# A change to a kernel

A Trainium2 kernel in Tile. Each change is traced through the code before it is run; then its result is given, and at the end why.

## The inputs

From the reference program:

~~~python
D_MODEL = 1024
BATCH = 1
SEQ = 1024
DEPTH = 2
D_MIX = D_MODEL
A_WIDTH = D_MIX // 2
A_GROUPS = 8
A_GDIM = A_WIDTH // A_GROUPS
CHUNK = 128
B_HEADS = 8
HEAD_DIM = (D_MIX - A_WIDTH) // B_HEADS
B_WIDTH = B_HEADS * HEAD_DIM
IDX_HEADS = 8
IDX_DIM = HEAD_DIM
TOPK_MAX = 256
Q_BLOCK = 128
ROPE_THETA = 10000.0
LN_EPS = 1e-5
ALPHA = (2.0 * DEPTH) ** 0.25
BETA = (8.0 * DEPTH) ** -0.25
SPLITS = (A_WIDTH, A_WIDTH, A_WIDTH, B_WIDTH, HEAD_DIM, HEAD_DIM, B_WIDTH,
          IDX_HEADS * IDX_DIM, IDX_DIM, IDX_HEADS)
D_IN = sum(SPLITS)
SPLIT_POINTS = tuple(int(p) for p in np.cumsum(SPLITS)[:-1])
DEPTH_2 = 1
N_HEADS = 8
N_KV_HEADS = 2
HEAD_DIM_2 = 64
GQA_GROUP = N_HEADS // N_KV_HEADS
ATTN_DIM = N_HEADS * HEAD_DIM_2
KV_DIM = N_KV_HEADS * HEAD_DIM_2
WINDOW = 128
ATTN_BLOCK = 128
ROT_DIM = HEAD_DIM_2 // 4
ROPE_THETA_2 = 500000.0
CONV_DIM = D_MODEL // 2
CONV_WIDTH = 3
PROJ_WIDTH = sum(SPLIT_SIZES)
N_GROUPS = 4
EXPERTS_PER_GROUP = 8
TOP_K = 2
def setup_inputs(seed=0):
    out = dict(first_inputs(seed))
    for name, value in second_inputs(seed + 1).items():
        if name != "x":
            out[name + "_2"] = value
    return out
def setup_inputs(seed=0):
    import zlib
    import numpy as np
    out = dict(_drawn_inputs(seed))
    spreads = {}
    factors = {'v_norm_g': 4.411,
     'v_norm_b': 4.388,
     'b_spatial': 3.148,
     'q_norm_g_2': 8.0,
     'k_norm_g_2': 8.0,
     'attn_sink_2': 8.0,
     'conv_b_2': 3.174,
     'b_router_group_2': 2.817,
     'b_router_expert_2': 6.383}
    for name, (base, spread) in spreads.items():
        noise = np.random.default_rng([zlib.crc32(name.encode()), seed]).standard_normal(out[name].shape)
        drawn = base * np.exp(spread * noise) if base else spread * noise
        out[name] = __import__('jax').numpy.asarray(drawn.astype(out[name].dtype))
    for name, factor in factors.items():
        out[name] = (out[name] * factor).astype(out[name].dtype)
    return out
~~~

## The kernel

This version passes the check below. Parts that the changes do not touch are left out, as marked.

~~~python
import math
from contextlib import ExitStack
import numpy as np
import concourse.bass as bass
import concourse.tile as tile
from concourse import mybir
from concourse._compat import with_exitstack
FT = mybir.dt.float32
FR = mybir.dt.float32r
BF = mybir.dt.bfloat16
I32 = mybir.dt.int32
I16 = mybir.dt.int16
U32 = mybir.dt.uint32
U16 = mybir.dt.uint16
F16 = mybir.dt.float16
AF = mybir.ActivationFunctionType
OP = mybir.AluOpType
AX = mybir.AxisListType
DVE = mybir.EngineType.DVE
SP = mybir.EngineType.SP
S = 1024
D = 1024
NT = 8
ALPHA = (2.0 * 2) ** 0.25
BIG = 1e30
SL = 96
NE = 32
# ... lines 28 to 32 left out
def tile_hybrid(ctx, tc, I, out):
    nc = tc.nc
    V, A, G, T = nc.vector, nc.scalar, nc.gpsimd, nc.tensor
    const = ctx.enter_context(tc.tile_pool(name="const", bufs=1))
    keep = ctx.enter_context(tc.tile_pool(name="keep", bufs=1))
    stage = ctx.enter_context(tc.tile_pool(name="stage", bufs=2))
    small = ctx.enter_context(tc.tile_pool(name="small", bufs=3))
    banks = {}
    psum2 = ctx.enter_context(tc.tile_pool(name="psum2", bufs=2, space=PSUM))
    def bank_plan(big, half, sm, tr, sc=0):
# ... lines 43 to 60 left out
    mhalf = const.tile([128, 16], FT, name="mhalf")
    V.memset(mhalf, -0.5)
    X = keep.tile([128, NT, 2, 512], FT, name="X")
# ... lines 64 to 83 left out
    def split(hi, lo, src, which="pool", sub=None):
# ... lines 85 to 90 left out
        return (sub or V).tensor_tensor(lo, src, hi.bitcast(FT), op=OP.subtract)
# ... lines 92 to 100 left out
    def wstage_(loads, k0, mul):
# ... lines 102 to 107 left out
        for src, w in loads:
# ... lines 109 to 114 left out
        hi = stage.tile([128, 2, 256], FR, name="whi", bufs=2)
        lo = stage.tile([128, 2, 256], FR, name="wlo", bufs=2)
# ... lines 117 to 143 left out
    def step(q):
# ... lines 145 to 150 left out
        ns, cost = ns if isinstance(ns, tuple) else (ns, 0.0)
# ... lines 152 to 186 left out
    def dense_nat(n, KT, lhs, tiles, evac, bgt=1300.0):
        nb = (len(tiles) + 3) // 4
        ps = [bank([128, 4, 256], "big") for _ in range(nb)]
        for k0 in range(0, KT, 2):
            hi, lo = wnext()
# ... lines 192 to 202 left out
    def dense_T(KT, rhs, evac, bgt=1300.0):
        ps = [bank([128, 1024], "big") for _ in range(2)]
        for k0 in range(0, KT, 2):
            hi, lo = wnext()
            for f in range(2):
                for kk in range(2):
                    k = k0 + kk
                    for h in range(2):
                        c = slice(h * 512, (h + 1) * 512)
                        mm3(ps[f][:, c], hi[:, kk, f * 128:(f + 1) * 128], lo[:, kk, f * 128:(f + 1) * 128],
# ... lines 213 to 217 left out
    def dense_T1(KT, rhs, evac, bgt=1300.0):
        ps = [None, None]
        for k0 in range(0, KT, 4):
            hi, lo = wnext()
            hi, lo = (x.rearrange("p a b -> p (a b)").rearrange("p (k c) -> p k c", c=128) for x in (hi, lo))
            for h in range(2):
                c = slice(h * 512, (h + 1) * 512)
                if k0 == 0:
                    ps[h] = bank([128, 512], "half")
                for kk in range(4):
                    k = k0 + kk
                    mm3(ps[h], hi[:, kk], lo[:, kk], rhs(k, 0)[:, c], rhs(k, 1)[:, c], start=(k == 0),
# ... lines 230 to 233 left out
    def load_row(dst, src, n):
        nc.sync.dma_start(dst, rows_of(src, n))
    def rms_tile(x, dst, g, scr):
        ss = small.tile([128, 1], FT, name="ss", bufs=8)
        A.activation(scr, x, AF.Square, accum_out=ss)
        ms = small.tile([128, 1], FT, name="ms", bufs=8)
        V.tensor_scalar(ms, ss, 1.0 / D, None, op0=OP.mult)
# ... lines 241 to 264 left out
    small1 = b1.enter_context(tc.tile_pool(name="small1", bufs=3))
    rows = b1.enter_context(tc.tile_pool(name="rows", bufs=1))
    big = b1.enter_context(tc.tile_pool(name="big1", bufs=2))
    att = b1.enter_context(tc.tile_pool(name="att", bufs=1))
    tmp = b1.enter_context(tc.tile_pool(name="tmp", bufs=2))
    xs = [dram.tile([S, D], FT, name=f"xs{i}") for i in range(2)]
    cosT = rows.tile([128, NT, 32], FT, name="cosT")
    sinT = rows.tile([128, NT, 32], FT, name="sinT")
    def rope_tables(after):
        posi = small1.tile([128, NT], I32, name="posi", bufs=1)
        d = nc.sync.dma_start(posi, bass.AP(tensor=I["positions"].tensor, offset=I["positions"].offset,
                                        ap=[[1, 128], [128, NT]]), allow_slow_non_contiguous=True)
        follow(d, after.ins.name, "not beside the first modulation rows")
        posf = small1.tile([128, NT], FT, name="posf", bufs=1)
        V.tensor_copy(posf, posi)
        invf = small1.tile([128, 32], FT, name="invf", bufs=1)
        load_row(invf, I["c_invf"], 32)
        w_ = [tmp.tile([128, NT, 64], FT, name="ang", tag="s2") for _ in range(2)]
        ang, kk, r = w_[0][:, :, 0:32], w_[1][:, :, 0:32], w_[1][:, :, 32:64]
# ... lines 284 to 287 left out
        for which, q in ((sinT, 0.0), (cosT, 0.25)):
            V.tensor_scalar(kk, ang, 1.0 / (2 * math.pi), q, op0=OP.mult, op1=OP.add)
            V.tensor_scalar(kk, kk, MAGIC, None, op0=OP.add)
            V.tensor_scalar(kk, kk, MAGIC, None, op0=OP.subtract)
# ... lines 292 to 297 left out
    cb = rows.tile([128, NT], FT, name="cb")
    def silu_c(c8):
        cc = bank([128, NT], "sm")
        T.transpose(cc, c8, ident[0:NT, 0:NT])
        th = small1.tile([128, NT], FT, name="cct", bufs=1)
        A.activation(th, cc, AF.Tanh, scale=0.5)
        V.scalar_tensor_tensor(th, th, 1.0, cc, op0=OP.add, op1=OP.mult)
        V.tensor_scalar(cb, th, 0.5, None, op0=OP.mult)
    def row4(name):
        return tmp.tile([128, D], FT, name=name, tag="w4", bufs=4)
    FP = ((1, 1), (1, 1), (1, 1), (1, 1))
# ... lines 309 to 315 stand in the diff
        cols = tmp.tile([128, 2, 2, 8], FT, name="cols", tag="s2")
        bcol, mcol = cols[:, 0], cols[:, 1]
        V.tensor_copy(bcol.rearrange("p a c -> p (a c)"), pb)
        V.tensor_scalar(bcol[:, 1, :], bcol[:, 1, :], 1.0, None, op0=OP.add)
        def products(c, n, e):
            accs = {}
            w_ = 128 * n
# ... lines 323 to 329 stand in the diff
                    raw = tmp.tile([128, kn, w_], FT, name="adaw", **FB[fb[0] % len(FB)])
                    fb[0] += 1
                    nc.sync.dma_start(raw, I["w_ada"][0, k0 * 128:(k0 + kn) * 128, c0:c0 + w_]
                                      .rearrange("(k p) c -> p k c", p=128))
                    for kk in range(kn):
                        k = k0 + kk
                        r, m = raw[:, kk, :], cb[:, k:k + 1]
                        if e[part] == "m":
                            T.matmul(pr, m, r, start=k == 0, stop=k == 7)
                        elif k == 0:
                            V.tensor_scalar(acc, r, m, None, op0=OP.mult)
                        else:
                            V.scalar_tensor_tensor(acc, r, m, acc, op0=OP.mult, op1=OP.add)
                if e[part] == "m":
                    A.activation(acc[0:1], pr, AF.Copy)
            return c, n, e, accs
        def use(c, n, e, accs):
            pm = bank([128, 2, n], "sm")
            for part in (1, 0):
                for cc in range(n):
                    np_ = 1 if e[part] == "m" else 128
                    T.matmul(pm[:, part, cc:cc + 1], accs[part][0:np_, cc * 128:(cc + 1) * 128], onesf[0:np_],
                             start=(part, cc) == (1, 0), stop=True, skip_group_check=True)
            r = V.tensor_tensor(mcol[:, :, c:c + n], pm, bcol[:, :, c:c + n], op=OP.add)
            for cc in range(c, c + n):
                for b in range(2):
                    ps = bank([128, 4, 128], "tr")
                    for j in range(4):
# ... lines 358 to 364 stand in the diff
                        A.activation(y, pv, AF.Identity, scale=mcol[:, 1, cc:cc + 1], bias=mcol[:, 0, cc:cc + 1])
                    else:
                        V.tensor_scalar(y, pv, mcol[:, 1, cc:cc + 1], mcol[:, 0, cc:cc + 1], op0=OP.mult, op1=OP.add)
                    (G if FP[cc // 2][b] else V).tensor_tensor(hT[1][:, cc, ts], y, hT[0][:, cc, ts].bitcast(FT), op=OP.subtract)
            return r
        last = None
        for grp in GRP:
            accs = products(*grp)
            if last:
                use(*last)
            last = accs
        return use(*last)
    FY = ((0, 1), (0, 1), (0, 1), (0, 0))
    GRP = ((0, 2, "vv"), (2, 2, "vv"), (4, 2, "vv"), (6, 2, "vv"))
    modd = dram.tile([6, D], FT, name="modd")
    ADA, SG1, SG2, SG3 = 650.0, 1400.0, 700.0, 700.0
# ... lines 381 to 389 stand in the diff
                                      .rearrange("(k p) c -> p k c", p=128))
                follow(d, after.ins.name, "not beside the first products")
                for kk in range(2):
                    if k + kk == 0:
                        V.tensor_scalar(acc, raw[:, 0, :], cb[:, 0:1], None, op0=OP.mult)
                    else:
                        V.scalar_tensor_tensor(acc, raw[:, kk, :], cb[:, k + kk:k + kk + 1], acc, op0=OP.mult, op1=OP.add)
                    yield ADA, ADC
            yield 1500.0
            ps = bank([128, 512], "sm")
            T.matmul(ps[0:1], onesf, acc, start=True, stop=True)
            yield 1500.0
            V.scalar_tensor_tensor(bt, ps[0:1], add, bt, op0=OP.add, op1=OP.add)
            if part == 2:
                V.tensor_scalar(bt, bt, 0.5 / ALPHA, None, op0=OP.mult)
            r = 3 * l + part
            nc.sync.dma_start(modd[r:r + 1, h * 512:(h + 1) * 512], bt)
            yield 100.0
    def mod_row(dst, l, part):
        load_row(dst, modd[3 * l + part], D)
    def run(g):
        for _ in g:
            pass
    def norm(dst, x, eps=1e-5):
        mv = stats(x, D)
        rs = small1.tile([128, 1], FT, name="rs", bufs=8)
        rsqrt(rs, mv[:, 1:2], eps, 1)
        nb = small1.tile([128, 1], FT, name="nb", bufs=8)
        V.scalar_tensor_tensor(nb, mv[:, 0:1], -1.0, rs, op0=OP.mult, op1=OP.mult)
        A.activation(dst, x, AF.Identity, scale=rs[:, 0:1], bias=nb[:, 0:1])
# ... lines 420 to 424 left out
        e.tensor_tensor(y, y, add, op=OP.add)
    def to_T(src, t, hi, lo, n, half=None):
        for b in range(n // 4) if half is None else (half,):
            ps = bank([128, 4, 128], "tr")
            for j in range(4):
                T.transpose(ps[:, j, :], src[:, (b * 4 + j) * 128:(b * 4 + j + 1) * 128], ident)
            d = (slice(None), slice(b * 4, b * 4 + 4), slice(t * 128, (t + 1) * 128))
            A.activation(hi[d], ps, AF.Copy)
            V.tensor_tensor(lo[d], ps, hi[d].bitcast(FT), op=OP.subtract)
    def rope(dst, src, t, H, eng):
        if t is None:
# ... lines 436 to 441 left out
        eng.tensor_tensor(tb[:, :, a], src[:, :, b], sw, op=OP.mult)
        eng.tensor_tensor(tb[:, :, b], src[:, :, a], sw, op=OP.mult)
        for c in (a, b):
            eng.tensor_tensor(dst[:, :, c], src[:, :, c], cw, op=OP.mult)
        eng.tensor_tensor(dst[:, :, a], dst[:, :, a], tb[:, :, a], op=OP.subtract)
        eng.tensor_tensor(dst[:, :, b], dst[:, :, b], tb[:, :, b], op=OP.add)
    def stack_T(hh, ll, src):
        for b in range(2):
            ps = bank([128, 4, 128], "tr")
            for j in range(4):
                T.transpose(ps[:, j, :], src[:, b * 4 + j, :, :].rearrange("p a d -> p (a d)"), ident)
# ... lines 453 to 455 left out
            V.tensor_tensor(ll[:, d], pv, hh[:, d].bitcast(FT), op=OP.subtract)
    def heads_T(src, pool, bufs):
        ps = bank([128, 4, 128], "tr")
        for j in range(4):
            T.transpose(ps[:, j, :], src[:, j * 128:(j + 1) * 128], ident)
        r = []
        for g in range(2):
            q = pool.tile([128, 4, 128], FR, name=f"qT{g}", tag="qT", bufs=bufs)
            hi, lo = slice(64 * g, 64 * g + 64), slice(64 - 64 * g, 128 - 64 * g)
            A.activation(q[hi], ps[hi], AF.Copy)
            V.tensor_tensor(q[lo], ps[hi], q[hi].bitcast(FT), op=OP.subtract)
# ... lines 467 to 470 left out
    cbias = att.tile([128, 256], BF, name="cbias")
    def causal_bias():
        z = tmp.tile([128, 256], FT, name="s2")
        G.memset(z, 0.0)
        G.affine_select(cbias, z, pattern=[[-1, 256]], compare_op=OP.is_ge, fill=-BIG, base=128,
                        channel_multiplier=1)
    def layer(l, xin, hT=None):
        if hT is None:
            hT = [big.tile([128, 8, S], FR, name="s32") for _ in range(2)]
# ... lines 480 to 482 left out
        sfp = X[:, :, 1, 0:224]
# ... lines 484 to 489 left out
        kst = [att.tile([128, S], FR, name=f"kst{i}") for i in range(2)]
        kist = [tmp.tile([128, S], FR, name=f"kist{i}", tag="k4", bufs=2) for i in range(2)]
        for c0, c1, st in ((152, 352, kist), (0, 224, kst)):
            kr = X[:, :, 1, c1:c1 + 128].rearrange("p t (a d) -> p t a d", a=2)
# ... lines 494 to 496 left out
        vst = att.tile([128, NT, 128], FR, name="vst")
        A.activation(vst[:, :, 0:64], sfp[:, :, 64:128], AF.Copy)
        V.tensor_tensor(vst[:, :, 64:128], sfp[:, :, 64:128], vst[:, :, 0:64].bitcast(FT), op=OP.subtract)
        widx = att.tile([128, NT, 8], FT, name="widx")
        V.tensor_scalar(widx, sfp[:, :, 216:224], 8 ** -0.5, None, op0=OP.mult)
        Z = att.tile([128, 6, 512], FT, name="Z")
        def ev_qi(c):
            def f(t, ps):
                A.activation(Z[:, t - 2:t, c * 256:(c + 1) * 256], ps, AF.Copy)
# ... lines 506 to 517 stand in the diff
        def select(i):
            z = i % 2
            n = 128 * (i + 1)
            npart, w_ = parts(n)
            qf = Z[:, i - 2, :]
            qv = qf.rearrange("p (h d) -> p h d", d=64)
            rope(qv, qv, i, 8, G)
            yield 0.0, True, 4500.0, 0.0
            sc = tmp.tile([128, n], FT, name="s4")
            qT = heads_T(qf, tmp, 4)
            headed.add(i)
            yield 1200.0, True, 0.0, 0.0
            for g in range(2):
                for j in range(4):
                    h = 2 * j + g
                    for p in range(npart):
                        ps = bank([128, 512], "sm")
# ... lines 535 to 541 stand in the diff
                            V.tensor_scalar(d, rel[:, :w_], widx[:, i, h:h + 1], None, op0=OP.mult)
                        else:
# ... lines 544 to 601 stand in the diff
            thr = small1.tile([128, 1], I32, name=f"thr{z}", bufs=1)
            V.tensor_scalar(thr, cand, 65536.0, None, op0=OP.mult)
            V.tensor_tensor(thr, thr, ci, op=OP.bitwise_or)
            thr = thr.bitcast(FT)
            cnt = small1.tile([128, 1], FT, name=f"cnt{z}")
# ... lines 607 to 624 stand in the diff
            T.matmul(pf[0:1, a:b], ones, fl[:, a:b], start=True, stop=True)
            f1 = small1.tile([1, 1], FT, name="f1", bufs=1)
            V.tensor_reduce(f1, pf[0:1, a:b], axis=AX.X, op=OP.add)
            fi = small1.tile([1, 1], I32, name="fi", bufs=1)
            V.tensor_scalar(fi, f1, 0.5, None, op0=OP.is_ge)
# ... lines 630 to 655 stand in the diff
        now[0] = dve[0] = 0.0
        streams.extend([stream(x), 0.0, False] for x in ((2, 4, 6), (3, 5, 7)))
        def ev_c(sl, c, scale=1.0):
            def f(t, ps):
                A.activation(X[:, t:t + 2, sl, c * 256:(c + 1) * 256], ps, AF.Copy, scale=scale)
            return f
        for c in range(2):
            dense_nat(256, 8, lhs, range(NT), ev_c(0, c))
        def sgu():
# ... lines 665 to 667 left out
            wmh = tmp.tile([128, 8, 128], FR, name="wmh", tag="w4", bufs=4)
            wml = tmp.tile([128, 8, 128], FR, name="wml", tag="w4", bufs=4)
            ws = tmp.tile([128, 8, 128], FT, name="ws", tag="w4", bufs=4)
            nc.sync.dma_start(ws, I["w_spatial"][l].rearrange("g t s -> t g s"))
            G.affine_select(ws, ws, pattern=[[0, 8], [-1, 128]], compare_op=OP.is_ge, fill=0.0, base=0,
                            channel_multiplier=1)
            bs = small1.tile([128, 8], FT, name="bs", bufs=1)
            nc.sync.dma_start(bs, I["b_spatial"][l].rearrange("g t -> t g"), allow_slow_non_contiguous=True)
            mvs = small1.tile([128, NT, 2], FT, name="mvs", bufs=1)
            for t in range(NT):
                st = small1.tile([128, 6], FT, name="bst1")
                V.bn_stats(st, X[:, t, 0, :])
                V.bn_aggr(mvs[:, t, :], st)
                yield 700.0, 650.0
            rsv = small1.tile([128, NT], FT, name="rsv", bufs=1)
            rsqrt(rsv, mvs[:, :, 1], 1e-5, NT)
            nbv = small1.tile([128, NT], FT, name="nbv", bufs=1)
            V.scalar_tensor_tensor(nbv, mvs[:, :, 0], -1.0, rsv, op0=OP.mult, op1=OP.mult)
            for t in range(NT):
                xv = X[:, t, 0, :]
                A.activation(xv, xv, AF.Identity, scale=rsv[:, t:t + 1], bias=nbv[:, t:t + 1])
                G.tensor_tensor(xv, xv, vg[:, 0, :], op=OP.mult)
                G.tensor_tensor(xv, xv, vg[:, 1, :], op=OP.add)
                yield SG1
            to_T(ws.rearrange("p g s -> p (g s)"), 0, wmh, wml, 8)
            yield 1300.0, 1200.0
            vss = {}
            for g in range(9):
                if g < 8:
                    vs = vss[g] = tmp.tile([128, 2, NT, 64], FR, name="vs", tag="w4", bufs=4)
                    split(vs[:, 0], vs[:, 1], X[:, :, 0, g * 64:(g + 1) * 64], "act", G)
                    yield SG2
# ... lines 700 to 705 left out
                xu = X[:, :, 1, g * 64:(g + 1) * 64]
                V.scalar_tensor_tensor(xu, ps, bs[:, g:g + 1], xu, op0=OP.add, op1=OP.mult)
                yield SG3, 660.0
# ... lines 709 to 714 left out
        def heads(t):
            qTs[t] = heads_T(X[:, t, 0, :], tmp, 4)
        free, taken = [], {}
        def front(u):
            t, g, pr = units[u]
            n = 128 * (t + 1)
            npart, w_ = parts(n)
            if (g, pr) == (0, 0):
                heads(t)
            bia = cbias[:, 128:256] if t == 0 else (cbias if t == 1 else bias[t])
# ... lines 725 to 727 left out
            else:
                P = taken[u] = [free.pop(0) for _ in range(2)]
            Ps[u] = P
            sm = small1.tile([128, 2], FT, name="psum_")
            for hh in range(2):
                j = 2 * pr + hh
                mx = small1.tile([128, 2], FT, name="mx")
                for p in range(npart):
                    c = slice(p * w_, (p + 1) * w_)
                    ps = bank([128, 512], "sc" if banks["sc"] else "sm")
                    for a in range(2):
                        T.matmul(ps[:, :w_], qTs[t][g][:, j, :], kst[a][:, c], start=a == 0, stop=a == 1)
                    V.tensor_tensor_reduce(P[hh][:, c], ps[:, :w_], bia[:, c], -0.125, mx[:, 0:1] if p else 3e38,
                                           OP.add, OP.min, mx[:, p:p + 1])
                Pv = P[hh][:, :n]
                A.activation(Pv, Pv, AF.Exp, bias=mx[:, npart - 1:npart], scale=-1.0, accum_out=sm[:, hh:hh + 1])
            rc = small1.tile([128, 2], FT, name="rc")
# ... lines 745 to 747 left out
        def back(u):
# ... lines 749 to 753 left out
            for j0 in range(0, t + 1, 2):
# ... lines 755 to 762 left out
                else:
                    pt2 = tmp.tile([128, 2, 2, 256], FR, name="pt2", tag="w4", bufs=4)
# ... lines 765 to 767 left out
                V.tensor_tensor(ptl[:, :jn], pv[:, :jn], pth[:, :jn].bitcast(FT), op=OP.subtract)
# ... lines 769 to 774 left out
            if pr == 1:
                yb = X[:, t, 0, :].rearrange("p (f c) -> p f c", f=4)
# ... lines 777 to 782 left out
        def attend():
            while done[0] < len(units):
                u = done[0]
                while fronts[0] < len(units):
# ... lines 787 to 792 left out
                    yield 200.0 + 1000.0 * (t + 1) / 4, 200.0 + 270.0 * (t + 1)
                if fronts[0] > u:
                    back(u)
                    done[0] += 1
                    yield 200.0 + 1000.0 * (t + 1) / 4, 200.0 + 270.0 * (t + 1)
                else:
                    yield 700.0
        for c in range(2):
            dense_nat(256, 8, lhs, range(NT), ev_c(0, c))
        def ropes():
            for t in range(NT):
                qv = X[:, t, 0, :].rearrange("p (h d) -> p h d", d=64)
                rope(qv, qv, t, 8, G)
                yield 3000.0
# ... lines 807 to 809 left out
        def ev_za(c):
            def f(t, ps):
                xa = X[:, t:t + 2, 1, c * 256:(c + 1) * 256]
# ... lines 813 to 818 left out
        ztd = dram.tile([128, 4, S], FT, name=f"ztd{l}")
        def ev_zb(f):
            def f_(h, ps):
                th = tmp.tile([128, 512], FT, name="s2")
                with tc.high_priority(offset=ZP):
                    A.activation(th, ps, AF.Tanh, scale=0.5)
# ... lines 825 to 832 left out
        for f in range(4):
            dense_T1(8, lambda k, a: hT[a][:, k, :], ev_zb(f), ZBB)
            if f == RA:
                bg_until(lambda: {4, 5} <= set(bias))
# ... lines 837 to 841 left out
        gate = [stage.tile([128, 512], FT, name="gate", tag="whi", bufs=2) for _ in range(2)]
        for h in range(2):
            load_row(gate[h], modd[3 * l + 2, h * 512:(h + 1) * 512], 512)
        wo = [big.tile([128, 2, 4, S], FR, name="s32") for _ in range(2)]
        def load_wo():
            for h in range(2):
                hs = slice(h * 512, (h + 1) * 512)
                for k in range(8):
                    raw = stage.tile([128, 512], FT, name="wraw", bufs=3)
                    nc.sync.dma_start(raw, I["w_out"][l, k * 128:(k + 1) * 128, hs])
                    w_ = wo[k // 4]
                    split(w_[:, 0, k % 4, hs], w_[:, 1, k % 4, hs], raw, "act", V if k % 4 in WOV else G)
                    yield WOY
        bg_until(lambda: {6, 7} <= scored)
        ln = [tmp.tile([128, 2, 512], FT, name="ln", tag="k4", bufs=2) for _ in range(2)]
# ... lines 857 to 860 left out
            load_row(shift, I["norm1_g_2"][0], D)
        else:
            scale1 = row4("scale1")
            mod_row(shift, 1, 0)
            mod_row(scale1, 1, 1)
        bg_until(lambda: 7 in bias)
# ... lines 867 to 878 stand in the diff
            late[:] = [LATE, d.ins.name]
            ps = bank([128, 4, 128], "tr")
            for j in range(4):
                T.transpose(ps[:, j, :], X[:, t, 1, j * 128:(j + 1) * 128], ident)
            ya = split_T(ps, "ya")
            yb = X[:, t, 0, :].rearrange("p (f c) -> p f c", f=4)
            V.tensor_tensor(yb, yb, zt, op=OP.mult)
            return ya, split_T(yb, "yb"), rt
        def fin2(t, ya, yb, rt):
            z = rt
            for h in range(2):
                hs = slice(h * 512, (h + 1) * 512)
                py = bank([128, 512], "half")
                for i, (hi, lo) in enumerate((ya, yb)):
                    for k in range(4):
                        mm3(py, hi[:, k, :], lo[:, k, :], wo[i][:, 0, k, hs], wo[i][:, 1, k, hs],
# ... lines 895 to 912 left out
        for _ in range(WOE):
            next(wo_, None)
        pend, halfway, seen = list(range(done[0] // 4)), [], done[0]
        while True:
            with tc.high_priority(offset=HATT):
                if next(att_, None) is None:
# ... lines 919 to 937 left out
            fin2(t, *fin1(t))
        bank_plan(2, 0, 2, 2)
        return xout
    ones = const.tile([128, 1], BF, name="ones")
    V.memset(ones, 1.0)
    onesf = const.tile([128, 1], FT, name="onesf")
# ... lines 944 to 952 stand in the diff
    silu_c(c8)
    causal_bias()
    for t in range(NT):
        norm(Xf[:, t, :], Xf[:, t, :])
    hT0 = [big.tile([128, 8, S], FR, name="s32") for _ in range(2)]
    rope_tables(first_h(hT0))
# ... lines 959 to 961 left out
    keep2 = ctx.enter_context(tc.tile_pool(name="keep2", bufs=1))
# ... lines 963 to 965 left out
    tmp2 = b2.enter_context(tc.tile_pool(name="tmp2", bufs=2))
    small2 = b2.enter_context(tc.tile_pool(name="small2", bufs=3))
    hT = [big2.tile([128, 8, S], FR, name="s32") for _ in range(2)]
# ... lines 969 to 973 left out
    attnf = f16.tile([128, 4, S], FT, name="attnf", tag="f16")
    convf = f16.tile([128, 4, S], FT, name="convf", tag="f16")
# ... lines 976 to 979 left out
    def ev_q2(dst, c0):
        def f(t, ps):
            A.activation(X[:, t:t + 2, dst, c0:c0 + 256], ps, AF.Copy)
# ... lines 983 to 993 left out
    wbias = att2.tile([128, 384], BF, name="wbias")
    wz = tmp2.tile([128, 384], FT, name="s2")
    G.memset(wz, 0.0)
    G.affine_select(wz[:, 0:128], wz[:, 0:128], pattern=[[1, 128]], compare_op=OP.is_ge, fill=-BIG, base=0,
                    channel_multiplier=-1)
    G.affine_select(wz[:, 256:384], wz[:, 256:384], pattern=[[-1, 128]], compare_op=OP.is_ge, fill=-BIG, base=0,
                    channel_multiplier=1)
    V.tensor_copy(wbias, wz)
    kst2 = [[att2.tile([128, S], FR, name=f"kst2_{j}{a}") for a in range(2)] for j in range(2)]
    vst2 = [att2.tile([128, NT, 128], FR, name=f"vst2_{j}") for j in range(2)]
# ... lines 1004 to 1008 left out
    def kv_prep():
        for j in range(2):
            vv = X[:, :, 1, 128 + 64 * j:192 + 64 * j]
            A.activation(vst2[j][:, :, 0:64], vv, AF.Copy)
            V.tensor_tensor(vst2[j][:, :, 64:128], vv, vst2[j][:, :, 0:64].bitcast(FT), op=OP.subtract)
        k = X[:, :, 1, 0:128].rearrange("p t (h d) -> p t h d", d=64)
        sq = X[:, :, 1, 256:384].rearrange("p t (h d) -> p t h d", d=64)
        G.tensor_tensor(sq, k, k, op=OP.mult)
        yield 3000.0
        ss = small2.tile([128, NT, 2], FT, name="kss", bufs=1)
        V.tensor_reduce(ss, sq, axis=AX.X, op=OP.add)
        V.tensor_scalar(ss, ss, 1.0 / 64, None, op0=OP.mult)
        rs = small2.tile([128, NT, 2], FT, name="krs", bufs=1)
        rsqrt(rs.rearrange("p t h -> p (t h)"), ss.rearrange("p t h -> p (t h)"), 1e-6, 16)
        yield 2000.0
        V.tensor_tensor(k, k, rs[:, :, :, None].to_broadcast([128, NT, 2, 64]), op=OP.mult)
        G.tensor_tensor(k, k, kg2[:, None, None, :].to_broadcast([128, NT, 2, 64]), op=OP.mult)
        yield 3000.0
# ... lines 1027 to 1029 left out
        yield 2000.0
        for j in range(2):
            kd = X[:, :, 1, 256 + 128 * j:384 + 128 * j].rearrange("p t (r d) -> p t r d", r=2)
            A.activation(kd[:, :, 0, :], k[:, :, j, :], AF.Copy)
            A.activation(kd[:, :, 1, :], k[:, :, j, :], AF.Copy)
            yield 1000.0
            stack_T(kst2[j][0], kst2[j][1], kd)
            yield 1500.0
    def q_prep(t):
        q = X[:, t, 0, :].rearrange("p (h d) -> p h d", d=64)
        ss = small2.tile([128, 8], FT, name="qss")
        sq = tmp2.tile([128, 8, 64], FT, name="s2")
        G.tensor_tensor(sq, q, q, op=OP.mult)
        V.tensor_reduce(ss, sq, axis=AX.X, op=OP.add)
        V.tensor_scalar(ss, ss, 1.0 / 64, None, op0=OP.mult)
        rs = small2.tile([128, 8], FT, name="qrs")
        rsqrt(rs, ss, 1e-6, 8)
# ... lines 1047 to 1081 left out
        V.tensor_tensor(sm, sm, mx, op=OP.add)
# ... lines 1083 to 1185 left out
    for br, src in enumerate((convf, attnf)):
# ... lines 1187 to 1226 left out
    G.iota(iot32, pattern=[[1, 32]], base=0, channel_multiplier=0, allow_small_or_imprecise_dtypes=True)
    rev = keep2.tile([128, 8], FT, name="rev")
    G.iota(rev, pattern=[[-1, 8]], base=8, channel_multiplier=0, allow_small_or_imprecise_dtypes=True)
    pcol1 = keep2.tile([128, 1], FT, name="pcol1")
    G.iota(pcol1, pattern=[[0, 1]], base=1, channel_multiplier=1, allow_small_or_imprecise_dtypes=True)
    kbase = keep2.tile([128, NT, 2], FT, name="kbase")
    G.iota(kbase, pattern=[[128, NT], [0, 2]], base=0, channel_multiplier=0, allow_small_or_imprecise_dtypes=True)
    iot128 = keep2.tile([128, 128], BF, name="iot128")
    G.iota(iot128, pattern=[[1, 128]], base=0, channel_multiplier=0, allow_small_or_imprecise_dtypes=True)
    lim = keep2.tile([128, NLIM], FT, name="lim")
    G.iota(lim, pattern=[[SL, NLIM]], base=SL, channel_multiplier=0, allow_small_or_imprecise_dtypes=True)
# ... lines 1238 to 1240 left out
    G.affine_select(tri, onesm, pattern=[[1, 128]], compare_op=OP.is_ge, fill=0.0, base=-1, channel_multiplier=-1)
    OHc = keep2.tile([128, 2, 32], BF, name="OHc")
    V.memset(OHc, 0.0)
    pos = keep2.tile([128, NT, 2], FT, name="pos")
# ... lines 1245 to 1254 left out
    def route(t, lg):
# ... lines 1256 to 1259 left out
        V.tensor_reduce(gm, gl, axis=AX.X, op=OP.max)
# ... lines 1261 to 1264 left out
        V.tensor_reduce(rg, og, axis=AX.X, op=OP.max)
# ... lines 1266 to 1300 left out
        ed, den, gt = f("ed", [2]), f("den", [2]), f("gt", [2, 2])
        A.activation(ed, m[:, :, 1], AF.Exp)
        V.tensor_reduce(pg, eg, axis=AX.X, op=OP.add)
        V.scalar_tensor_tensor(den, ed, 1.0, pg, op0=OP.add, op1=OP.mult)
# ... lines 1305 to 1345 left out
    for t in range(NT):
# ... lines 1347 to 1358 left out
        for _ in range(PRE[t]):
# ... lines 1360 to 1370 left out
        pl = bank([128, 64], "sm")
# ... lines 1372 to 1380 left out
    cnt = keep2.tile([128, NE], FT, name="cnt")
# ... lines 1382 to 1385 left out
    mo = ctx.enter_context(tc.tile_pool(name="moe", bufs=1))
    rt = ctx.enter_context(tc.tile_pool(name="route", bufs=1))
    listed = []
    def lists(pl=None):
        if pl is None:
            pl = bank([128, 512], "sm")
# ... lines 1392 to 1407 left out
        return G.indirect_dma_start(out=XG[b][0:SL], out_offset=None, in_=h2d,
                             in_offset=bass.IndirectOffsetOnAxis(ap=tcol, axis=0), bounds_check=S - 1, oob_is_err=False)
    def split_e(raw):
        w_ = mo.tile([128, 2, 8 * 256], FR, name="ew", bufs=3)
# ... lines 1412 to 1448 left out
        py = bank([SL, 2, 512], "big")
# ... lines 1450 to 1457 left out
        return G.indirect_dma_start(out=out, out_offset=bass.IndirectOffsetOnAxis(ap=ycol, axis=0), in_=yt,
                                    in_offset=None, bounds_check=S - 1, oob_is_err=False, compute_op=OP.add)
# ... lines 1460 to 1498 left out
        G.iota(iov, pattern=[[1, NOV]], base=0, channel_multiplier=0, allow_small_or_imprecise_dtypes=True)
        V.tensor_tensor(ovx, bc(cum[:, None, :], [128, NOV, NE]), bc(iov[:, :, None], [128, NOV, NE]), op=OP.is_le)
        V.tensor_reduce(ex, ovx, axis=AX.X, op=OP.add)
        V.tensor_tensor(ovx, ovx, bc(nbk[:, None, :], [128, NOV, NE]), op=OP.mult)
        V.tensor_reduce(sh, ovx, axis=AX.X, op=OP.add)
        V.tensor_tensor(sh, sh, iov, op=OP.subtract)
# ... lines 1505 to 1558 left out
~~~

## The check

Each version is built for the chip and then run in the instruction-level simulator with its race detector on. The run must end, and the outputs must be finite and agree with the reference within bounds. A version can fail by a data race, a semaphore race, a deadlock, NaN or inf, wrong values, a read of memory that it has not written, or a refusal by the build. The simulator fills memory that was never written with NaN and refuses most reads of bytes that still belong to an earlier tile. Tile gives a tile its slot at its first write; tiles of one tag take their slots in the order in which the code first writes them, while other ready work may be reordered; a deadlock over slots is found when the kernel is built.

## Change 1, to the kernel above

~~~diff
--- before.py
+++ after.py
@@ -309,7 +309,7 @@
     FB = 4 * [dict(tag="w4", bufs=4)] + 2 * [dict(tag="s4")] + 2 * [dict(tag="k4", bufs=2)]
     fb = [0]
     def first_h(hT):
-        bt = tmp.tile([16, 128], FT, name="badat", tag="r2", bufs=7)
+        bt = tmp.tile([16, 128], FT, name="badat", tag="r2", bufs=6)
         nc.sync.dma_start(bt, I["b_ada"][0, 0:2 * D].rearrange("(c p) -> c p", p=128))
         pb = bank([128, 16], "sm")
         T.transpose(pb, bt, ident[0:16, 0:16])
@@ -323,7 +323,7 @@
             kn = 8 // n
             for part in (1, 0):
                 c0 = part * D + c * 128
-                acc = accs[part] = tmp.tile([128, w_], FT, name="acc", tag="r2", bufs=7)
+                acc = accs[part] = tmp.tile([128, w_], FT, name="acc", tag="r2", bufs=6)
                 if e[part] == "m":
                     pr = bank([1, w_], "sm")
                 for k0 in range(0, 8, kn):
@@ -358,7 +358,7 @@
                         T.transpose(ps[:, j, :], Xf[:, 4 * b + j, cc * 128:(cc + 1) * 128], ident)
                     ts = slice(b * 512, (b + 1) * 512)
                     pv = ps.rearrange("p a b -> p (a b)")
-                    y = tmp.tile([128, 512], FT, name="yT", tag="r2", bufs=7)
+                    y = tmp.tile([128, 512], FT, name="yT", tag="r2", bufs=6)
                     A.activation(hT[0][:, cc, ts], pv, AF.Identity, scale=mcol[:, 1, cc:cc + 1],
                                  bias=mcol[:, 0, cc:cc + 1])
                     if FY[cc // 2][b]:
@@ -381,9 +381,9 @@
     def ada_late(l, part, add, after):
         for h in range(2):
             c0 = part * D + h * 512
-            bt = tmp.tile([1, 512], FT, name="bt", tag="r2", bufs=7)
+            bt = tmp.tile([1, 512], FT, name="bt", tag="r2", bufs=6)
             nc.sync.dma_start(bt, I["b_ada"][l:l + 1, c0:c0 + 512])
-            acc = tmp.tile([128, 512], FT, name="ada", tag="r2", bufs=7)
+            acc = tmp.tile([128, 512], FT, name="ada", tag="r2", bufs=6)
             for k in range(0, 8, 2):
                 raw = tmp.tile([128, 2, 512], FT, name="adaw", tag="w4", bufs=4)
                 d = nc.sync.dma_start(raw, I["w_ada"][l, k * 128:(k + 2) * 128, c0:c0 + 512]
@@ -506,12 +506,11 @@
             return f
         for c in range(2):
             dense_nat(256, 8, lhs, range(2, NT), ev_qi(c))
-        bias, bias_, kept = {}, {}, {}
+        bias, bias_ = {}, {}
         fl = small1.tile([128, 6], BF, name="fl", bufs=1)
         scd = dram.tile([128, 6, S], FT, name=f"scd{l}")
-        junk = tmp.tile([128, S], BF, name="junk", tag="r2", bufs=7)
         headed, scored = set(), set()
-        def count(src, thr, op, z):
+        def count(src, thr, op, z, junk):
             cnt = small1.tile([128, 1], FT, name=f"cnt{z}")
             V.tensor_scalar(junk[:, :src.shape[1]], src, thr, 0.0, op0=op, op1=OP.add, accum_out=cnt)
             return cnt
@@ -535,7 +534,7 @@
                         for a in range(2):
                             T.matmul(ps[:, :w_], qT[g][:, j, :], kist[a][:, p * w_:(p + 1) * w_], start=a == 0,
                                      stop=a == 1)
-                        rel = tmp.tile([128, 512], FT, name="rel", tag="r2", bufs=7)
+                        rel = tmp.tile([128, 512], FT, name="rel", tag="r2", bufs=6)
                         A.activation(rel[:, :w_], ps[:, :w_], AF.Relu, scale=0.125)
                         d = sc[:, p * w_:(p + 1) * w_]
                         if h == 0:
@@ -544,58 +543,80 @@
                             V.scalar_tensor_tensor(d, rel[:, :w_], widx[:, i, h:h + 1], d, op0=OP.mult, op1=OP.add)
                         yield 60.0 + 1.04 * w_, False, 0.0, 2 * w_ / 2.4
             scored.add(i)
+            code = tmp.tile([128, n], I16, name="code", tag="r2", bufs=6)
+            ss = small1.tile([128, 1], FT, name=f"cnt{z}")
+            A.activation(code.bitcast(BF), sc, AF.Square, accum_out=ss)
+            sq = small1.tile([128, 1], FT, name=f"xb{z}")
+            V.tensor_scalar(sq, ss, 1.0 / (n * 250.0 ** 2), 1e-15, op0=OP.mult, op1=OP.max)
+            scl = small1.tile([128, 1], FT, name=f"few{z}", bufs=1)
+            G.tensor_tensor(scl, sq, mhalf[:, :1], op=OP.pow)
             G.affine_select(sc[:, n - 128:n], sc[:, n - 128:n], pattern=[[-1, 128]], compare_op=OP.is_ge,
-                            fill=-3e38, base=0, channel_multiplier=1)
-            up = tmp.tile([128, n], I16, name="up", tag="r2", bufs=7)
+                            fill=-BIG, base=0, channel_multiplier=1)
+            A.activation(code, sc, AF.Identity, scale=scl[:, 0:1], bias=near[:, 0:1])
+            nc.sync.dma_start(scd[:, i - 2, :n], sc)
+            gt = bias_[i] = att.tile([128, n], BF, name=f"bias{i}")
+            yield 300.0, False, 2500.0 + n, 0.0
+            cand = None
+            for b in range(12 if i == 2 else 9, -1, -1):
+                x = small1.tile([128, 1], FT, name=f"xb{z}")
+                cnt = count(code, cand[:, 0:1] if cand is not None else 0.0, OP.is_ge, z, gt)
+                V.tensor_scalar(x, cnt, 256.0, -float(2 ** b), op0=OP.is_lt, op1=OP.mult)
+                c2 = small1.tile([128, 1], FT, name=f"cand{z}")
+                V.tensor_scalar(c2, x, 2.0 ** (b - 1) if b else 0.0, cand[:, 0:1] if cand is not None else 0.0,
+                                op0=OP.add, op1=OP.add)
+                cand = c2
+                yield 360.0 + .52 * n, False, 0.0, 0.0
+            cnt = count(code, cand[:, 0:1], OP.is_gt, z, gt)
+            K2 = small1.tile([128, 1], FT, name=f"K2{z}", bufs=1)
+            V.tensor_scalar(K2, cnt, -1.0, 256.0, op0=OP.mult, op1=OP.add)
+            V.tensor_scalar(fl[:, i - 2:i - 1], K2, 8.0, None, op0=OP.is_gt)
+            V.scalar_tensor_tensor(sc, gt, -1e38, sc, op0=OP.mult, op1=OP.add)
+            yield 400.0 + 1.3 * n, False, 0.0, 0.0
+            m8 = small1.tile([128, 8], FT, name=f"m8{z}", bufs=1)
+            V.max(m8, sc)
+            thr = nth(m8, K2, z)
+            V.tensor_scalar(e8_[z], m8, thr[:, 0:1], 0.0, op0=OP.is_gt, op1=OP.add, accum_out=cnt)
+            V.tensor_scalar(K2, cnt, -1.0, K2[:, 0:1], op0=OP.mult, op1=OP.add)
+            pl = tmp.tile([128, n], F16, name="pl", tag="r2", bufs=6)
+            V.scalar_tensor_tensor(pl, sc, thr[:, 0:1], place[:, :n], op0=OP.is_equal, op1=OP.mult)
+            yield 500.0 + 1.1 * n, False, 0.0, 0.0
+            V.max(m8, pl)
+            last = nth(m8, K2, z)
+            V.scalar_tensor_tensor(gt, sc, thr[:, 0:1], gt, op0=OP.is_gt, op1=OP.add)
+            yield 300.0 + 1.2 * n, False, 0.0, 0.0
+            V.scalar_tensor_tensor(gt, pl, last[:, 0:1], gt, op0=OP.is_ge, op1=OP.add)
+            V.tensor_scalar(gt, gt, 0.5, -BIG, op0=OP.is_lt, op1=OP.mult)
+            yield 200.0 + .9 * n, False, 0.0, 0.0
+            bias[i] = gt
+        e8_ = [small1.tile([128, 8], FT, name=f"e8{z}", bufs=1) for z in range(2)]
+        def nth(m8, k, z):
+            r = small1.tile([128, 1], FT, name=f"lcand{z}", bufs=2)
+            V.scalar_tensor_tensor(e8_[z], rank8, k[:, 0:1], m8, op0=OP.is_equal, op1=OP.mult)
+            V.tensor_reduce(r, e8_[z], axis=AX.X, op=OP.add)
+            return r
+        def halves(i, sc, up, lw, gt):
+            n = 128 * (i + 1)
+            cnt, x, pos, few, K, cand, c = (small1.tile([128, 1], FT, name=f"half{j}", bufs=1) for j in range(7))
+            def search(src, K, cand, top):
+                for b in range(top, -1, -1):
+                    V.tensor_scalar(gt, src, cand[:, 0:1], 0.0, op0=OP.is_ge, op1=OP.add, accum_out=cnt)
+                    V.tensor_scalar(x, cnt, K[:, 0:1], -float(2 ** b), op0=OP.is_lt, op1=OP.mult)
+                    V.scalar_tensor_tensor(cand, x, 2.0 ** (b - 1) if b else 0.0, cand, op0=OP.add, op1=OP.add)
             V.tensor_copy(up, sc.bitcast(I16)[:, 1:2 * n:2])
-            yield 100.0 + .55 * n, False, 0.0, 0.0
-            cnt = count(up, 0.0, OP.is_ge, z)
-            pos = small1.tile([128, 1], FT, name=f"pos{z}", bufs=1)
+            V.tensor_scalar(gt, up, 0.0, 0.0, op0=OP.is_ge, op1=OP.add, accum_out=cnt)
             V.tensor_scalar(pos, cnt, 256.0, None, op0=OP.is_ge)
-            few = small1.tile([128, 1], FT, name=f"few{z}", bufs=1)
             V.scalar_tensor_tensor(few, cnt, 256.0, cnt, op0=OP.is_lt, op1=OP.mult)
-            K = small1.tile([128, 1], FT, name=f"K{z}", bufs=1)
             V.tensor_scalar(K, pos, float(256 - (n - 255)), float(n - 255), op0=OP.mult, op1=OP.add)
             V.tensor_tensor(K, K, few, op=OP.add)
-            cand = small1.tile([128, 1], FT, name=f"cand{z}")
             V.tensor_scalar(cand, pos, 32768.0, -16384.0, op0=OP.mult, op1=OP.add)
-            yield 700.0 + .52 * n, False, 0.0, 0.0
-            for b in range(14, -1, -1):
-                x = small1.tile([128, 1], FT, name=f"xb{z}")
-                cnt = count(up, cand[:, 0:1], OP.is_ge, z)
-                V.tensor_scalar(x, cnt, K[:, 0:1], -float(2 ** b), op0=OP.is_lt, op1=OP.mult)
-                c2 = small1.tile([128, 1], FT, name=f"cand{z}")
-                V.scalar_tensor_tensor(c2, x, 2.0 ** (b - 1) if b else 0.0, cand, op0=OP.add, op1=OP.add)
-                cand = c2
-                yield 360.0 + .52 * n, False, 0.0, 0.0
-            K2, lw = lower(i, sc, up, K, cand, z)
-            m8 = small1.tile([128, 8], FT, name=f"m8{z}", bufs=1)
-            V.max(m8, lw)
-            V.tensor_scalar(fl[:, i - 2:i - 1], K2, 8.0, None, op0=OP.is_gt)
-            yield 400.0 + 2.7 * n, False, 0.0, 0.0
-            c = small1.tile([128, 1], FT, name=f"lcand{z}", bufs=1)
-            e8 = small1.tile([128, 8], FT, name=f"e8{z}", bufs=1)
-            V.scalar_tensor_tensor(e8, rank8, K2[:, 0:1], m8, op0=OP.is_equal, op1=OP.mult)
-            V.tensor_reduce(c, e8, axis=AX.X, op=OP.add)
-            gt = bias_[i] = att.tile([128, n], BF, name=f"bias{i}")
-            kept[i] = small1.tile([128, 2], FT, name=f"kept{i}", bufs=1)
-            V.tensor_copy(kept[i][:, 0:1], K)
-            V.tensor_copy(kept[i][:, 1:2], cand)
-            nc.sync.dma_start(scd[:, i - 2, :n], sc)
-            yield 600.0, False, 0.0, 0.0
-            for cost in choose(sc, gt, c, cand, z):
-                yield cost, False, 0.0, 0.0
-            bias[i] = gt
-        def lower(i, sc, up, K, cand, z, lw=None):
-            n = 128 * (i + 1)
-            cnt = count(up, cand[:, 0:1], OP.is_gt, z)
-            K2 = small1.tile([128, 1], FT, name=f"K2{z}", bufs=1)
-            V.tensor_tensor(K2, K, cnt, op=OP.subtract)
-            if lw is None:
-                lw = tmp.tile([128, n], U16, name="lw", tag="r2", bufs=7)
+            search(up, K, cand, 14)
+            V.tensor_scalar(gt, up, cand[:, 0:1], 0.0, op0=OP.is_gt, op1=OP.add, accum_out=cnt)
+            V.tensor_tensor(K, K, cnt, op=OP.subtract)
             V.scalar_tensor_tensor(lw, up, cand[:, 0:1], sc.bitcast(U16)[:, 0:2 * n:2], op0=OP.is_equal, op1=OP.mult)
-            return K2, lw
-        def choose(sc, gt, c, cand, z, eq=None, pre=None):
+            V.memset(c, 32768.0)
+            search(lw, K, c, 15)
+            return c, cand
+        def choose(sc, gt, c, cand, z, eq, pre):
             n = sc.shape[1]
             ci = small1.tile([128, 1], I32, name=f"ci{z}", bufs=1)
             V.tensor_copy(ci, c)
@@ -607,18 +628,12 @@
             V.tensor_scalar(gt, sc, thr[:, 0:1], 0.0, op0=OP.is_gt, op1=OP.add, accum_out=cnt)
             need = small1.tile([128, 1], FT, name=f"need{z}", bufs=1)
             V.tensor_scalar(need, cnt, -1.0, 256.0, op0=OP.mult, op1=OP.add)
-            yield 500.0 + 1.1 * n
-            if eq is None:
-                eq = tmp.tile([128, n], BF, name="eq", tag="r2", bufs=7)
-                pre = tmp.tile([128, n], F16, name="pre", tag="r2", bufs=7)
             V.tensor_scalar(eq, sc, thr[:, 0:1], None, op0=OP.is_equal)
             V.tensor_tensor_scan(pre, ones[:, 0:1].to_broadcast([128, n]), eq, 0.0, op0=OP.mult, op1=OP.add)
-            yield 200.0 + 1.6 * n
             V.tensor_scalar(pre, pre, need[:, 0:1], None, op0=OP.is_le)
             V.tensor_tensor(eq, eq, pre, op=OP.mult)
             V.tensor_tensor(gt, gt, eq, op=OP.add)
             V.tensor_scalar(gt, gt, -1.0, BIG, op0=OP.add, op1=OP.mult)
-            yield 300.0 + 1.6 * n
         def recheck(tiles):
             a, b = tiles[0] - 2, tiles[-1] - 1
             pf = bank([128, 512], "sm")
@@ -630,26 +645,16 @@
             many = nc.values_load(fi[0:1, 0:1], engines=(DVE, SP), min_val=0, max_val=1)
             sct = tmp.tile([128, S], FT, name="sct", tag="w4", bufs=4)
             wt = [tmp.tile([128, 2, S], I16, name="wt", tag="w4", bufs=4) for _ in range(2)]
-            c = small1.tile([128, 1], FT, name="lcand0", bufs=1)
-            cnt = small1.tile([128, 1], FT, name="cnt0")
-            x = small1.tile([128, 1], FT, name="xl", bufs=1)
             for arm in tc.Switch({DVE: many, SP: many}, 2):
                 if arm == 1:
                     for i in tiles:
                         n = 128 * (i + 1)
-                        sc, cand = sct[:, :n], kept[i][:, 1:2]
+                        sc = sct[:, :n]
                         up, lw = wt[0][:, 0, :n], wt[0][:, 1, :n].bitcast(U16)
                         eq, pre = wt[1][:, 0, :n].bitcast(BF), wt[1][:, 1, :n].bitcast(F16)
                         nc.sync.dma_start(sc, scd[:, i - 2, :n])
-                        V.tensor_copy(up, sc.bitcast(I16)[:, 1:2 * n:2])
-                        K2, _ = lower(i, sc, up, kept[i][:, 0:1], cand, 0, lw)
-                        V.memset(c, 32768.0)
-                        for b in range(15, -1, -1):
-                            V.tensor_scalar(junk[:, :n], lw, c[:, 0:1], 0.0, op0=OP.is_ge, op1=OP.add, accum_out=cnt)
-                            V.tensor_scalar(x, cnt, K2[:, 0:1], -float(2 ** b), op0=OP.is_lt, op1=OP.mult)
-                            V.scalar_tensor_tensor(c, x, 2.0 ** (b - 1) if b else 0.0, c, op0=OP.add, op1=OP.add)
-                        for _ in choose(sc, bias_[i], c, cand, 0, eq, pre):
-                            pass
+                        c, cand = halves(i, sc, up, lw, bias_[i])
+                        choose(sc, bias_[i], c, cand, 0, eq, pre)
         def stream(tiles):
             for i in tiles:
                 yield from select(i)
@@ -867,12 +872,12 @@
         free.extend(tmp.tile([128, S], FT, name="P", tag="s4") for _ in range(2))
         xout = xs[l]
         def split_T(src, name):
-            hi = tmp.tile([128, 4, 128], FR, name=name + "h", tag="r2", bufs=7)
-            lo = tmp.tile([128, 4, 128], FR, name=name + "l", tag="r2", bufs=7)
+            hi = tmp.tile([128, 4, 128], FR, name=name + "h", tag="r2", bufs=6)
+            lo = tmp.tile([128, 4, 128], FR, name=name + "l", tag="r2", bufs=6)
             split(hi, lo, src, "act")
             return hi, lo
         def fin1(t):
-            zt = tmp.tile([128, 4, 128], FT, name="zt", tag="r2", bufs=7)
+            zt = tmp.tile([128, 4, 128], FT, name="zt", tag="r2", bufs=6)
             nc.sync.dma_start(zt, ztd[:, :, t * 128:(t + 1) * 128])
             rt = tmp.tile([128, D], FT, name="rt", tag="w4", bufs=4)
             d = nc.sync.dma_start(rt, xin[t * 128:(t + 1) * 128, :])
@@ -944,9 +949,15 @@
     V.memset(onesf, 1.0)
     rank8 = const.tile([128, 8], FT, name="rank8")
     G.iota(rank8, pattern=[[1, 8]], base=1, channel_multiplier=0, allow_small_or_imprecise_dtypes=True)
+    near = const.tile([128, 1], FT, name="near")
+    V.memset(near, 0.4995)
+    place_ = tmp.tile([128, S], FT, name="sc0", tag="s4")
+    G.iota(place_, pattern=[[-1, S]], base=S, channel_multiplier=0, allow_small_or_imprecise_dtypes=True)
+    place = rows.tile([128, S], F16, name="place")
+    V.tensor_copy(place, place_)
     whole_plan()
     x0 = I["x"].rearrange("b s d -> (b s) d")
-    c8 = tmp.tile([NT, 128], FT, name="c8", tag="r2", bufs=7)
+    c8 = tmp.tile([NT, 128], FT, name="c8", tag="r2", bufs=6)
     nc.sync.dma_start(c8, I["c"][0].rearrange("(k p) -> k p", p=128))
     for t in range(NT):
         nc.sync.dma_start(Xf[:, t, :], x0[t * 128:(t + 1) * 128, :])
~~~

### Trace

1. The hunks in order.
 - Tag `r2` of `tmp` goes from 7 to 6 buffers in every user (`badat`, `acc`, `yT`, `bt`, `ada`, `rel`, `split_T`, `zt`, `c8`).
 - `junk` and `kept` go; `count` takes its scrap tile as an argument.
 - `select` is rewritten: int16 `code`, a 10- or 13-trip search, `scd` written earlier, ties by `place`.
 - `nth` and `e8_` are new; `lower` becomes `halves`; `choose` loses its yields and optional tiles.
 - `recheck` calls `halves`, then `choose`.
 - `near`, `place_` (tag `s4`) and `place` (pool `rows`) are added before the layers.

2. `r2` slots. Could six deadlock? In `first_h`, `products(*grp)` runs before `use(*last)`, so 2 + 2 `acc` tiles are live and one `yT` makes 5; `bt` is read into `pb` beforehand. In the search each stream holds `rel` while scoring, then `code` until the `is_gt` count, then `pl`: one long-lived tile per stream. With `bt` and `ada` of one background generator that is about 4, plus a transient `rel`. The old stream held two (`eq`, `pre`) beside the permanent `junk`. `fin1` takes `zt`, two `ya`, two `yb`: 5. The loop around `fin1` and `fin2` is left out; the printed part of `fin2` takes no `r2` tile and its matmuls do not need the next `fin1`, so a waiting write is released by them. No cycle is shown.

3. Space. `r2` loses a 2 KiB slot; `place` is 1024 × 2 = 2048 bytes. Small tiles: `pos`, `K` (two each), six `kept` and `xl` go, 11 in all; seven `half`, two more `lcand` and `near` arrive, 10. Growth is about nil in the first phase and one small constant afterwards.

4. New names. `near`, `place`, `rank8` and `mhalf` are written before the layers run; `e8_` and `nth` are bound after `select` is defined, but `select` is a generator that runs later. `place_` is written whole by `G.iota`, then copied. Its values 1024..1 are exact in fp16. Closed.

5. First writes in `select`. `A.activation(code.bitcast(BF), sc, AF.Square, accum_out=ss)` only uses `code` as scrap; the second ACTIVATE overwrites all n elements. `sq` is max(ss/(n·62500), 1e-15), and `scl` = sq^-0.5 = 250/rms. Can the mask overflow? `scl` is at most 3.2e7, so -1e30 becomes about -3e37, finite. Its int16 conversion must land low; the Trainium skill does not say how an out-of-range conversion ends. Saturation to -32768 is the ordinary reading, and below every candidate.

6. Search, run by hand. For i=3, b=9: count of `code >= 0`; x = 0 or -512; c2 = x + 256, so ±256. b=8 adds ±128; b=1 adds ±1; b=0 adds 0 or -1. Range [-512, 511]. For i=2, b=12 starts with ±2048: range [-4096, 4095].

7. Can the 256th code lie outside that range? Above: 256 entries over about 511/250 = 2.04 rms would give 256 × 4.18 = 1070 > n ≤ 1024 in units of mean square, impossible. Below, i=3: row 384 has 385 valid, so at least 130 entries lie at or under the threshold; 130 × 2.05² = 546 > 512, impossible. i=4: 513 - 255 = 258, 1084 > 640. i=7: 642 entries, far over 1024. i=2: 257 - 255 = 2 entries; 2 × 16.4² = 537 > 384, impossible. The sum is taken before masking over all n columns, so the bound covers valid entries. The floor 1e-15 only shrinks codes.

8. Selection. `cnt` counts codes above `cand`, hence under 256, and `K2 = 256 - cnt` is at least 1. `gt` is 1 on those; `sc = gt * -1e38 + sc` pushes them under the mask's -1e30 and leaves the others exact, since adding -0 changes nothing. Scaling and rounding are monotone, so the K2-th largest remaining value is the 256th overall. `V.max` gives eight; `nth` picks entry K2 by `rank8`, exactly, as the other products are zero.

9. Ties. `cnt` becomes how many of `m8` exceed `thr`, `K2` is lowered by it, and `pl` holds `place` where `sc == thr`. The K2-th largest `pl` is the K2-th earliest tied column. `gt` then gains `sc > thr` and `pl >= last`; pushed entries satisfy neither, and `last` is at least 1. The last line makes 0 for chosen, -1e30 for the rest. Matches the old `(gt-1)*BIG`.

10. K2 over 8. `nth` returns 0 and the bias is wrong, but `fl[:, i - 2:i - 1]` holds 1, and `recheck` redoes the tile. Does it read altered scores? `nc.sync.dma_start(scd[:, i - 2, :n], sc)` stands after `affine_select` and before the `-1e38` write. Tile records the write-after-read, and every semaphore is its own, so `scd` has the plain masked scores.

11. `halves`. `half0..6` map to cnt, x, pos, few, K, cand, c; all are written before read. K is 256 or n-255+`few`, as before; `cand` starts at ±16384 and runs 14..0; the lower half starts at 32768 and runs 15..0. Masked -1e30 still has the largest magnitude among negatives, the property -3e38 gave. The returned `c, cand` fit `choose`. `gt` as scrap is `bias_[i]`, which `choose` then overwrites from `sc` fully.

12. Small tags. `lcand{z}` has 2 buffers everywhere it is now made; `thr` and `last` are its two live tiles. `K2{z}`, `m8{z}` and `few{z}` have one, each consumed before the stream's next tile. The streams use z = 0 and z = 1. `e8_[z]` is one tile per stream, rewritten in order on VectorE.

13. Operands. `G.tensor_tensor` with `pow` touches SBUF only, as GpSimd must. All new VectorE operands are full-partition SBUF, so the quadrant warning of the Trainium skill's VectorE page does not bite. Accumulators are fp32.

14. Weighing. No race, slot cycle or unwritten read shows up. The riskiest new access is the in-place `-1e38` write to `sc` against the `scd` transfer, closed by Tile's tracked dependency; the riskiest arithmetic is the short search range, closed by the bound of step 7. What remains is the conversion of the mask to int16 and the left-out `fin` loop. The forecast is a pass.

Verdict before the run: it passes the check (chance of passing: 80 in 100).

### Result

The version passed the check. It also gave the right result on a Trainium2 chip.

## Why change 1 passed

A near version produced NaN or inf:

~~~text
NonfiniteError: dt.float32@s4_1350_set:[[384, 128], [1, 384]]_scaled_and_biased has 8128 nonfinite elements, 16.536458333333336%
~~~

From that version to this one:

~~~diff
--- before.py
+++ after.py
@@ -548,9 +548,9 @@
             A.activation(code.bitcast(BF), sc, AF.Square, accum_out=ss)
             sq = small1.tile([128, 1], FT, name=f"xb{z}")
-            V.tensor_scalar(sq, ss, 1.0 / (n * 250.0 ** 2), 1e-30, op0=OP.mult, op1=OP.max)
+            V.tensor_scalar(sq, ss, 1.0 / (n * 250.0 ** 2), 1e-15, op0=OP.mult, op1=OP.max)
             scl = small1.tile([128, 1], FT, name=f"few{z}", bufs=1)
             G.tensor_tensor(scl, sq, mhalf[:, :1], op=OP.pow)
             G.affine_select(sc[:, n - 128:n], sc[:, n - 128:n], pattern=[[-1, 128]], compare_op=OP.is_ge,
-                            fill=-3e38, base=0, channel_multiplier=1)
+                            fill=-BIG, base=0, channel_multiplier=1)
             A.activation(code, sc, AF.Identity, scale=scl[:, 0:1], bias=near[:, 0:1])
             nc.sync.dma_start(scd[:, i - 2, :n], sc)
~~~

The place most easily broken is `A.activation(code, sc, AF.Identity, scale=scl[:, 0:1], bias=near[:, 0:1])`, because ScalarE forms scale × in + bias in fp32 (a skill page), and `sc` already carries the mask. `scl` is `sq` to the power -0.5, roughly 250 divided by the row's rms. With `fill=-3e38`, any `scl` above about 1.13 passes the fp32 limit of about 3.4e38.

The near version's message fits exactly: the `s4` operand has 128 rows of 384, so it is tile i=2, and 8128 = 128·127/2 is the count of entries the causal `affine_select` masks there; 8128/49152 is 16.536%. The message names the `scaled_and_biased` value, before any int16 conversion.

Here the fill is `-BIG`, -1e30, and the floor 1e-15 caps `scl` at about 3.16e7, so the product is at most about 3.2e37 in magnitude. The fill change removes the overflow seen. The floor covers a row of tiny scores, where 1e-30 would allow a scale of 1e15 and -1e45; that case is not run. The rule, that the scaled mask must stay finite in fp32, comes from the code and the message.

The kernel before the change also filled with -3e38, but never multiplied the masked scores by a scale.

The trace in hindsight. Step 5 decided it: it took the floor, the cap of 3.2e7 and -3e37 and found the scaled mask finite, which is what the near version lacked. Recounted, the other numbers hold: ranges [-512, 511] and [-4096, 4095], 256 × 4.18 = 1070, 546, 1084 and 537. Step 3 miscounts the small tiles: `choose` is now called with z = 0 alone, so `ci1`, `thr1` and `need1` go as well, which makes 14 gone against 10 new. Its conclusion that space hardly grows stands all the more. Step 5 also rested on a guess about out-of-range int16 conversion; the right result in the simulator and on the chip settles that for these inputs. Step 2 rested on the left-out loop around `fin1`; the build settles that no slot deadlock arises. Step 14 put the search range first, though the near run shows the scaled mask was the line that breaks.

To carry over. When masked scores are newly passed through an ACTIVATE with a computed scale, multiply the mask's fill by the largest scale the floor allows and check that it stays finite in fp32 before the output conversion.
